# A change to a kernel

A Trainium2 kernel in raw Bass. Each change is traced through the code before it is run; then its result is given, and at the end why.

## The inputs

From the reference program:

~~~python
D_MODEL = 1024
BATCH = 1
SEQ = 256
DEPTH = 2
CTX_LEN = 256
GRID_W = 64
N_HEADS = 8
N_KV_HEADS = 2
HEAD_DIM = 64
ATTN_W = N_HEADS * HEAD_DIM
KV_W = N_KV_HEADS * HEAD_DIM
CONV_W = D_MODEL - ATTN_W
MIX_W = ATTN_W + CONV_W
IN_W = ATTN_W + 2 * KV_W + 2 * CONV_W
CONV_K = 31
D_FF = 2816
N_EXPERTS = 8
TOP_K = 2
Q_BLOCK = 128
ROPE_THETA = 10000.0
EPS = 1e-6
kernel_name = "hybrid_attn_conformer_moe_prefix_dit"
_drawn_inputs = setup_inputs
def setup_inputs(seed: int = 0) -> dict:
    key = jax.random.key(seed)
    ks = jax.random.split(key, 32)
    f32 = jnp.float32
    n_dense = (DEPTH + 1) // 2
    n_moe = DEPTH // 2
    def nrm(k, shape, scale):
        return jax.random.normal(k, shape, f32) * scale
    return dict(
        x=nrm(ks[0], (BATCH, SEQ, D_MODEL), 1.0),
        c=nrm(ks[1], (BATCH, D_MODEL), 1.0),
        ctx=nrm(ks[2], (BATCH, CTX_LEN, D_MODEL), 1.0),
        c_ctx=nrm(ks[3], (D_MODEL,), 1.0),
        w_ada=nrm(ks[4], (DEPTH, D_MODEL, 6 * D_MODEL), D_MODEL ** -0.5),
        b_ada=nrm(ks[5], (DEPTH, 6 * D_MODEL), 0.01),
        norm1_g=1.0 + nrm(ks[6], (DEPTH, D_MODEL), 0.01),
        w_in=nrm(ks[7], (DEPTH, D_MODEL, IN_W), D_MODEL ** -0.5),
        q_norm_g=1.0 + nrm(ks[8], (DEPTH, HEAD_DIM), 0.01),
        k_norm_g=1.0 + nrm(ks[9], (DEPTH, HEAD_DIM), 0.01),
        dw_w=nrm(ks[10], (DEPTH, CONV_K, CONV_W), CONV_K ** -0.5),
        dw_b=nrm(ks[11], (DEPTH, CONV_W), 0.01),
        conv_ln_g=1.0 + nrm(ks[12], (DEPTH, CONV_W), 0.01),
        conv_ln_b=nrm(ks[13], (DEPTH, CONV_W), 0.01),
        w_out=nrm(ks[14], (DEPTH, MIX_W, D_MODEL), MIX_W ** -0.5),
        norm2_g=1.0 + nrm(ks[15], (DEPTH, D_MODEL), 0.01),
        ffn_w1=nrm(ks[16], (n_dense, D_MODEL, D_FF), D_MODEL ** -0.5),
        ffn_w3=nrm(ks[17], (n_dense, D_MODEL, D_FF), D_MODEL ** -0.5),
        ffn_w2=nrm(ks[18], (n_dense, D_FF, D_MODEL), D_FF ** -0.5),
        router_w=nrm(ks[19], (n_moe, D_MODEL, N_EXPERTS), D_MODEL ** -0.5),
        router_b=nrm(ks[20], (n_moe, N_EXPERTS), 0.01),
        exp_w1=nrm(ks[21], (n_moe, N_EXPERTS, D_MODEL, D_FF), D_MODEL ** -0.5),
        exp_w3=nrm(ks[22], (n_moe, N_EXPERTS, D_MODEL, D_FF), D_MODEL ** -0.5),
        exp_w2=nrm(ks[23], (n_moe, N_EXPERTS, D_FF, D_MODEL), D_FF ** -0.5),
        final_g=1.0 + nrm(ks[24], (D_MODEL,), 0.01),
    )
def setup_inputs(seed=0):
    import zlib
    import numpy as np
    out = dict(_drawn_inputs(seed))
    spreads = {}
    factors = {'norm1_g': 8.0,
     'q_norm_g': 8.0,
     'k_norm_g': 8.0,
     'dw_b': 8.0,
     'conv_ln_g': 4.259,
     'conv_ln_b': 5.171,
     'router_b': 30.343,
     'final_g': 32.361,
     'norm2_g': 3.202}
    for name, (base, spread) in spreads.items():
        noise = np.random.default_rng([zlib.crc32(name.encode()), seed]).standard_normal(out[name].shape)
        drawn = base * np.exp(spread * noise) if base else spread * noise
        out[name] = __import__('jax').numpy.asarray(drawn.astype(out[name].dtype))
    for name, factor in factors.items():
        out[name] = (out[name] * factor).astype(out[name].dtype)
    return out
~~~

## The kernel

This version passes the check below. Parts that the changes do not touch are left out, as marked.

~~~python
from contextlib import ExitStack
import concourse.bass as bass
from concourse import mybir
ALU = mybir.AluOpType
ACT = mybir.ActivationFunctionType
F32 = mybir.dt.float32
F32R = mybir.dt.float32r
AX = mybir.AxisListType.X
P = 128
D = 1024
KT = D // P
S = 256
TT = 2 * S
# ... lines 14 to 21 left out
NE = 8
EPS = 1e-6
C = 128
ROUNDS = -(-S // C)
# ... lines 26 to 29 left out
TAIL = OFF[4] + SLOT
RING = TAIL + 3 * D
# ... lines 32 to 42 left out
TILES = [4, 4, 4, 4, 4, 2]
# ... lines 44 to 71 left out
def backbone(nc, t, out):
    with ExitStack() as ctx:
        def sb(name, cols, rows=P):
            return ctx.enter_context(nc.sbuf_tensor(name, [rows, cols], F32))
        def sem(name):
            return ctx.enter_context(nc.semaphore(name))
        def view(name, cols, base, at):
            return nc.alloc_sbuf_tensor_at(name, [P, cols], F32R, offset=base + 4 * at)
# ... lines 80 to 82 left out
        tail_r = view("tail_halves", RING - TAIL, ring_base, TAIL)
        xT_base = nc.sbuf_base
        xT = sb("xT", KT * TT)
        hT_base = nc.sbuf_base
        hT = sb("hT", KT * TT)
        hT_r = view("hT_halves", KT * TT, hT_base, 0)
# ... lines 89 to 94 stand in the diff
        dwt = sb("conv_weights", 248)
        rows = scr[:, 0:4 * P]
# ... lines 97 to 100 left out
        rw = sb("router_w", KT * NE)
        rb = sb("router_b", NE)
        att = sb("softmax_stats", 4 * 32)
# ... lines 104 to 106 left out
        gate_col = sb("gate_of_slot", 2)
# ... lines 108 to 111 left out
        bank = [ctx.enter_context(nc.psum_tensor(f"bank{i}", [P, 512], F32)) for i in range(8)]
        xv = xT[:, :].rearrange("p (c t) -> p c t", c=KT)
        hv = hT[:, :].rearrange("p (c t) -> p c t", c=KT)
# ... lines 115 to 118 left out
        ident = const("ident")
# ... lines 120 to 124 left out
        o = 3584 + 8 * (S + 2 * PAD)
        tmpA = [scr[:, o:o + 512], scr[:, o + 512:o + 1024]]
        rstd = scr[:, o + 1280:o + 1792]
        assert o + 1792 + 4 * P <= 8192
        acc = [ring[:, TAIL + i * 512:TAIL + (i + 1) * 512] for i in range(NC)]
# ... lines 130 to 149 stand in the diff
        def raw_unit(v):
            return ring[:, raw_at(v):raw_at(v) + UNIT]
# ... lines 152 to 172 left out
        once = {n: sem(n) for n in ["norm_mm", "norm_inv", "norm_spread", "ks_mm", "ks_ready", "v_mm", "v_ready", "conv3", "mean_mm"]}
        L = [{n: sem(f"{n}_{l}") for n in names} | once for l in range(2)]
        const_in, rows_in, x_in, vec_in = sem("const_in"), sem("rows_in"), sem("x_in"), sem("vec_in")
        vec_mm, vec_ready, xt_mm, xt_ready, silu_ready = (
            sem("vec_mm"), sem("vec_ready"), sem("xt_mm"), sem("xt_ready"), sem("silu_ready"))
        f_mm, f_silu, a_ready, y_mm, x2 = sem("f_mm"), sem("f_silu"), sem("a_ready"), sem("y_mm"), sem("x2")
        hi_ready, lo_ready, y_part = sem("hi_ready"), sem("lo_ready"), sem("y_part")
# ... lines 180 to 190 stand in the diff
            sem(n) for n in ["xf", "sqf", "sumf", "rootf", "invf", "outn", "stored"])
        norm_mm, norm_inv, norm_spread = once["norm_mm"], once["norm_inv"], once["norm_spread"]
        mod_mm, mod_row, mod_t, mod_done = sem("mod_mm"), sem("mod_row"), sem("mod_t"), sem("mod_done")
        filled = [sem(f"slot_filled_{s}") for s in range(SLOTS)]
        dve_chain = sem("dve_chain")
        most_ready = sem("most_ready")
        eps_ready = sem("eps_ready")
# ... lines 198 to 200 left out
        def slot(n, k, w, at=0, halves=False):
# ... lines 202 to 249 left out
        last = {}
# ... lines 251 to 285 left out
        def tap_order(l):
            if l == 0:
                order = [0] * 24 + [0, 1] * 7 + [1] * 10 + [1, 2] * 14 + [2, 3] * 17 + [3] * 14
            else:
                order = [0] * 15 + [0, 1] * 8 + [0, 1, 2] * 8 + [1, 2] * 15 + [2] * 8
# ... lines 291 to 296 left out
            assert all(d in (0, TAPS) for d in done)
            return steps
# ... lines 299 to 312 stand in the diff
        cv = comb[:, 0:2 * NE].rearrange("p (e n) -> p e n", n=2)
        def rounds(eng, body, end):
            assert ROUNDS == 2
# ... lines 316 to 326 left out
        def _(sp):
            sp.dma_start(rows[0:48, 0:P], t["b_ada"][0].rearrange("(a p) -> a p", p=P)).then_inc(rows_in, 16)
            sp.dma_start(rows[48:96, 0:P], t["b_ada"][1].rearrange("(a p) -> a p", p=P)).then_inc(rows_in, 16)
            sp.dma_start(rows[96:104, 0:P], t["c"].rearrange("b (a p) -> (b a) p", p=P)).then_inc(rows_in, 16)
            sp.dma_start(rows[104:112, 0:P], t["c_ctx"].rearrange("(a p) -> a p", p=P)).then_inc(rows_in, 16)
            sp.dma_start(rows[112:120, 0:P], t["final_g"].rearrange("(a p) -> a p", p=P)).then_inc(rows_in, 16)
# ... lines 333 to 384 left out
        def _(pe):
# ... lines 386 to 431 left out
            for l in range(2):
# ... lines 433 to 540 left out
                U = pairs(l)
# ... lines 542 to 544 left out
                def score(p):
                    c, qt, k0, sg = U[p]
# ... lines 547 to 551 left out
                    for hh in range(2):
                        key = qn[4] if c // 2 == hh else kswap
# ... lines 554 to 557 left out
                for st in range(len(U) + 2):
# ... lines 559 to 594 left out
                    if 0 <= p < len(U):
                        c, qt, k0, sg = U[p]
# ... lines 597 to 639 left out
                if l == 0:
                    pe.wait_ge(lo_ready, piece_count(1))
                    for k in range(KT):
                        pe.wait_ge(lo_ready, h_count(k))
                        for half in range(2):
                            b = bank[2 * half][:, :]
                            hi, lo = piece_hi[half][:, k, :], piece(half, True)[:, k, :]
# ... lines 647 to 651 left out
                    for n in range(1, NF):
# ... lines 653 to 656 left out
                        for half in range(2):
# ... lines 658 to 660 left out
                            for k in range(KT):
                                hi, lo = piece_hi[h % 2][:, k, :], piece(h, True)[:, k, :]
# ... lines 663 to 666 left out
                    def second_row(n, d):
                        b = bank[(d + 4) % 8][:, :]
                        hi = f2_hi[n % 2][:, d * P:(d + 1) * P]
                        lo = f2_row(n, True)[:, d * P:(d + 1) * P]
# ... lines 671 to 688 left out
                    for d in range(KT):
                        norm_stat(L[1]["sq1"], hv, d, TT)
            pe.wait_ge(rows_in, 16 * 12)
            pe.wait_ge(vec_in, 16 * 10)
            for k in range(KT):
                if k < 6:
# ... lines 695 to 710 stand in the diff
            mm(bank[5][:, NE:2 * NE], const("before"), mask[1], start=True, stop=False)
# ... lines 712 to 740 stand in the diff
                mm(ps, to, y_lo[:, half * 512:(half + 1) * 512], start=False, stop=True).then_inc(misc_mm, 1)
# ... lines 742 to 753 stand in the diff
                i.then_inc(misc_mm, 1)
            def experts(r):
# ... lines 756 to 760 left out
                def unit_first(g, m, part):
                    e, j = divmod(g, CH)
                    v = UNITS * r + H_UNIT[g, m, part]
                    kk = KT // halves(j)
                    hi = hi_unit(v).rearrange("p (k n) -> p k n", k=kk)
                    lo = lo_unit(v).rearrange("p (k n) -> p k n", k=kk)
                    ps = bank[2 * (g % 2) + m][0:C, 0:TILES[j] * P]
# ... lines 768 to 776 stand in the diff
                    pe.wait_ge(a_tlo, NG * r + g + 1)
                    if j == 0 and NE * r + e:
                        pe.wait_ge(yt_ready, 2 * (NE * r + e))
                    for part in range(halves(j)):
                        if j == 0 and part == 1:
# ... lines 782 to 787 stand in the diff
                        pe.wait_ge(unit_lo, v + 1)
                        for i_ in range(2):
                            q = 2 * part + i_
                            a, z = j == 0 and q == 0, j == CH - 1 and q == 1
                            for d in range(2):
                                ps = bank[4 + d][0:C, :]
                                cols = slice(d * 512, (d + 1) * 512)
                                mm(ps, aT_hi[:, q, :], hi[:, i_, cols], start=a, stop=False)
                                mm(ps, aT_lo[:, q, :], hi[:, i_, cols], start=False, stop=False)
                                i = mm(ps, aT_hi[:, q, :], lo[:, i_, cols], start=False, stop=z)
                        i.then_inc(unit_done, 1)
                def rows_at(e, pr):
                    if e:
# ... lines 801 to 808 stand in the diff
                        for part in range(halves(j)):
                            at = (j, m * halves(j) + part)
# ... lines 811 to 817 stand in the diff
                                rows_at(e, 0)
                            if at == (2, 1):
# ... lines 820 to 830 stand in the diff
                        second(g - 1)
                turn(NG - 1)
                second(NG - 1)
            def last_scatter(r, last):
                for pr in range(4):
# ... lines 836 to 838 left out
        def _(act):
# ... lines 840 to 849 left out
            act.dma_start(rb[:, :], t["router_b"][0:1, :].to_broadcast([P, NE])).then_inc(vec_in, 16)
# ... lines 851 to 853 left out
            def norm_root(number, T, done, ps=bank[4]):
                act.wait_ge(norm_mm, number)
                f(rstd[0:T // 4, 0:P], ps[0:T // 4, 0:P], ACT.Sqrt, bias=eps[0:T // 4, 0:1]).then_inc(done, 1)
# ... lines 857 to 903 left out
            for l in range(2):
# ... lines 905 to 963 left out
                U = pairs(l)
# ... lines 965 to 1004 left out
                for c in range(KT):
                    act.wait_ge(m["x1"], ns * (c + 1))
                    f(sq2[:, c, 0:TQ], xv[:, c, 0:TQ], ACT.Square).then_inc(m["sq2"], 1)
# ... lines 1008 to 1018 left out
                if l == 0:
                    for n in range(NF):
# ... lines 1021 to 1026 left out
                        f(aT[n], bank[n % 2][:, :], ACT.Silu).then_inc(f_silu, 1)
                        if n < NF - 1:
                            piece_halves(2 * n + 2)
# ... lines 1030 to 1038 stand in the diff
                for d in range(2):
# ... lines 1040 to 1053 stand in the diff
                    f(act_tok[:, 0:n], bank[2 * (g % 2)][0:C, 0:n], ACT.Silu).then_inc(a_silu, 1)
                def turned(g):
                    act.wait_ge(a_mm, NG * r + g + 1)
                    n = TILES[g % CH]
                    f(aT_hi[:, 0:n, :], bank[6][:, 0:n * C].rearrange("p (q t) -> p q t", q=n),
# ... lines 1059 to 1066 stand in the diff
                        for part in range(halves(j)):
                            at = (j, m * halves(j) + part)
                            if g and at[1] == 1:
                                turned(g - 1)
                            if e and at == (1, 1):
# ... lines 1072 to 1095 stand in the diff
                    for pr in range(4):
                        half, n = divmod(pr, 2)
                        act.wait_ge(xf, pr + 1)
                        f(hT[:, pr * 512:(pr + 1) * 512], ftok[:, n, half, :], ACT.Square,
                          accum_out=att[:, 2 * n + half:2 * n + half + 1]).then_inc(sqf, 1)
                    for n in range(2):
                        act.wait_ge(sumf, n + 1)
                        f(att[:, 6 + n:7 + n], att[:, 4 + n:5 + n], ACT.Sqrt, bias=eps[:, 0:1],
                          scale=1 / D).then_inc(rootf, 1)
            rounds(act, experts, last_rows)
        @block.vector
        def _(dve):
            chain = [0]
            def link(ins):
                chain[0] += 1
                ins.then_inc(dve_chain, 1)
                dve.wait_ge(dve_chain, chain[0])
            ts, tt, stt = dve.tensor_scalar, dve.tensor_tensor, dve.scalar_tensor_tensor
# ... lines 1114 to 1123 left out
            def scale(c, T, done):
                tt(hv[:, c, 0:T], xv[:, c, 0:T], bank[5][:, 0:T], ALU.mult).then_inc(done, 1)
            def residual(ps, l, c, gate, sg, done):
                x = xv[:, c, sg * S:(sg + 1) * S]
                stt(out=x, in0=ps[:, sg * S:(sg + 1) * S], scalar=mods[l][:, gate + c, sg:sg + 1],
                    in1=x, op0=ALU.mult, op1=ALU.add).then_inc(done, 1)
# ... lines 1130 to 1141 left out
            def modulation(l, b):
                turn = MOD_TURNS.index((l, b))
                dve.wait_ge(mod_t, turn + 1)
                lo = 16 * b
                bias = vec1[:, l * 48 + lo:l * 48 + lo + 16].rearrange("p (m v) -> p m v", v=1).to_broadcast([P, 16, 2])
                ps = bank[7][:, :].rearrange("p (m q) -> p m q", q=32)[:, :, 0:2]
# ... lines 1148 to 1157 left out
            for l in range(2):
# ... lines 1159 to 1243 left out
                U = pairs(l)
                for st in range(len(U) + 1):
# ... lines 1246 to 1258 left out
                    if st:
                        n = TT - U[st - 1][2] * P
                        for hh in range(2):
# ... lines 1262 to 1264 left out
                            pr = prob[2 * ((st - 1) % 2) + hh][:, 0:n]
# ... lines 1266 to 1284 left out
                for c in range(KT + 2):
                    if c < KT:
                        scale(c, TQ, m["scaled2"])
                    if l == 1 and c >= KT:
                        dve.wait_ge(m["scaled2"], c - 1)
                        h = hv[:, c - 2, 0:TQ]
                        ts(h, h, gains[1][1][:, c - 2, 0:1], mods[1][:, 24 + c - 2, 0:1],
                           ALU.mult, ALU.add).then_inc(h2_late, 1)
                    if l == 0 and c >= 2:
                        dve.wait_ge(hi_ready, h_count(c - 2))
                        tt(h_lo[c - 2], hv[:, c - 2, :], h_hi[c - 2].bitcast(F32), ALU.subtract).then_inc(lo_ready, 1)
                if l == 0:
                    for n in range(NF):
# ... lines 1298 to 1306 left out
                        tt(aT[n], aT[n], bank[2 + n % 2][:, :], ALU.mult).then_inc(a_ready, 1)
# ... lines 1308 to 1320 left out
            def both(a):
                return a.rearrange("p (v e) -> p v e", v=1).to_broadcast([P, 2, NE])
            lg, r1, s1, lg2, r2, s2, t1 = (rt[:, 16 * i:16 * i + 16].rearrange("p (n e) -> p n e", n=2)
                                           for i in range(7))
            m1, q1, m2, q2, dm, ed, den, g1, g2 = (per_token(i) for i in range(9))
# ... lines 1326 to 1334 stand in the diff
            link(dve.reduce_max(q1, r1, AX))
            link(tt(s1, r1, spread(q1), ALU.is_equal))
            link(stt(out=lg2, in0=s1, scalar=-3e38, in1=lg, op0=ALU.mult, op1=ALU.add))
            link(dve.reduce_max(m2, lg2, AX))
            link(tt(r2, lg2, spread(m2), ALU.is_equal))
            link(tt(r2, r2, rev, ALU.mult))
            link(dve.reduce_max(q2, r2, AX))
            link(tt(s2, r2, spread(q2), ALU.is_equal))
            tt(masks, s1, s2, ALU.add).then_inc(mask_ready, 1)
# ... lines 1344 to 1349 stand in the diff
            def gates():
                dve.wait_ge(ed_ready, 1)
                link(ts(den, ed, 1.0, None, ALU.add))
                link(dve.reciprocal(g1, den))
                link(tt(g2, ed, g1, ALU.mult))
                link(tt(t1, s1, spread(g1), ALU.mult))
                link(tt(r2, s2, spread(g2), ALU.mult))
                tt(cv.rearrange("p e n -> p n e"), r2, t1, ALU.add).then_inc(gate_ready, 1)
            def fullest():
                dve.wait_ge(pos_mm, 2)
                link(dve.reduce_max(den[:, 0:1], bank[4][:, 0:NE], AX))
# ... lines 1361 to 1367 stand in the diff
                        in1=gate_b[0:C, 2 * d:2 * d + 2, :], op0=ALU.mult, op1=ALU.mult).then_inc(yt_ready, 1)
            def rows_rest(e, r):
                for d in range(2):
                    dve.wait_ge(yh_ready, 2 * (NE * r + e) + d + 1)
                    cols = slice(d * 512, (d + 1) * 512)
# ... lines 1373 to 1394 stand in the diff
                    n = TILES[g % CH] * P
                    tt(act_tok[:, 0:n], act_tok[:, 0:n], bank[2 * (g % 2) + 1][0:C, 0:n], ALU.mult).then_inc(a_tok, 1)
                def turned(g):
                    dve.wait_ge(a_thi, NG * r + g + 1)
                    n = TILES[g % CH]
                    tt(aT_lo[:, 0:n, :], bank[6][:, 0:n * C].rearrange("p (q t) -> p q t", q=n),
                       aT_hi[:, 0:n, :].bitcast(F32), ALU.subtract).then_inc(a_tlo, 1)
# ... lines 1402 to 1424 stand in the diff
                        for part in range(halves(j)):
                            at = (j, m * halves(j) + part)
# ... lines 1427 to 1433 left out
                                rows_at(e, 1)
                            if at == (2, 2):
# ... lines 1436 to 1447 stand in the diff
                        for part in range(halves((g - 1) % CH)):
                            if j == 1 and part == 0:
                                rows_at(e, 0)
                            if j == 2 and part == 0:
                                rows_at(e, 3)
                            if e + r == 0 and j == 2 and part == 1:
                                gate_rows(0)
                            split_lo(UNITS * r + Y_UNIT[g - 1, part] + HIS - 2, UNITS * (r + 1))
                turned(NG - 1)
            def last_rows(r, last):
# ... lines 1458 to 1464 stand in the diff
                        tt(att[:, 4 + n:5 + n], att[:, 2 * n:2 * n + 1], att[:, 2 * n + 1:2 * n + 2],
                           ALU.add).then_inc(sumf, 1)
                    def inverse(n):
                        dve.wait_ge(rootf, n + 1)
                        dve.reciprocal(att[:, 8 + n:9 + n], att[:, 6 + n:7 + n]).then_inc(invf, 1)
# ... lines 1470 to 1477 stand in the diff
                    sum_of_squares(1)
                    dve.wait_ge(xf, 4)
                    dve.wait_ge(final_in, 16)
# ... lines 1481 to 1525 left out
~~~

## The check

Each version is built for the chip and then run in the instruction-level simulator with its race detector on. The run must end, and the outputs must be finite and agree with the reference within bounds. A version can fail by a data race, a semaphore race, a deadlock, NaN or inf, wrong values, a read of memory that it has not written, or a refusal by the build. The simulator fills memory that was never written with NaN and refuses most reads of bytes that still belong to an earlier tile.

## Change 1, to the kernel above

~~~diff
--- before.py
+++ after.py
@@ -89,6 +89,7 @@
         scr_base = nc.sbuf_base
         scr = sb("scratch", 8192)
         scr_r = view("scratch_halves", 8192, scr_base, 0)
+        con_base = nc.sbuf_base
         con = sb("constants", NCONST)
         vec1 = sb("vec1", 120)
         vec2 = sb("vec2", 56)
@@ -130,20 +131,25 @@
         tmpB = [ring[:, TAIL + 2048 + i * 512:TAIL + 2560 + i * 512] for i in range(2)]
         aT = [scr[:, i * 512:(i + 1) * 512] for i in range(16)] + \
              [ring[:, TAIL + i * 512:TAIL + (i + 1) * 512] for i in range(6)]
-        h2tok = scr[:, 0:2048].rearrange("p (n d) -> p n d", n=2)
+        rest_c = view("row_rest_constants", 512, con_base, P)
+        h2_hi = scr_r[:, 0:2048].rearrange("p (n d) -> p n d", n=2)
+        h2_lo = [[tail_r[:, 2048:2560], tail_r[:, 2560:3072]], [scr_r[:, 7680:8192], rest_c[:, :]]]
+        lgT = scr[0:NE, 4096:4096 + S]
         ftok = scr[:, 2048:4096].rearrange("p (n h d) -> p n h d", n=2, h=2)
         gate_b = xv[:, 0:4, 0:S]
-        final_b = xv[:, 4:8, 0:S]
+        final_b = xT[:, 2048:3072]
         y_hi = scr_r[0:C, 4096:5120]
         y_lo = scr_r[0:C, 5120:6144]
         y_tok = scr[0:C, 5120:6144]
         act_tok = scr[0:C, 6144:6656]
         aT_hi = scr_r[:, 6656:7168].rearrange("p (q t) -> p q t", q=4)
         aT_lo = scr_r[:, 7168:7680].rearrange("p (q t) -> p q t", q=4)
-        xg_hi = [hT_r[:, i * 2048:i * 2048 + 1024].rearrange("p (k t) -> p k t", k=KT) for i in range(2)]
-        xg_lo = [hT_r[:, i * 2048 + 1024:i * 2048 + 2048].rearrange("p (k t) -> p k t", k=KT) for i in range(2)]
+        xg = view("gathered_halves", 3 * 2048, xT_base, 2048)
+        xg_hi = [xg[:, i * 2048:i * 2048 + 1024].rearrange("p (k t) -> p k t", k=KT) for i in range(3)]
+        xg_lo = [xg[:, i * 2048 + 1024:i * 2048 + 2048].rearrange("p (k t) -> p k t", k=KT) for i in range(3)]
         xT_r = view("xT_halves", KT * TT, xT_base, 0)
-        sel = [xT[:, i * TT + S:(i + 1) * TT].rearrange("p (n t) -> p n t", n=2) for i in range(2)]
+        sel_r = [xT_r[:, n * TT + S:(n + 1) * TT] for n in range(2)]
+        sel = [xT[:, n * TT + S:(n + 1) * TT] for n in range(2)]
         selT = [xT_r[0:C, (2 + i) * TT + S:(3 + i) * TT] for i in range(2)]
         lo_r = [view(f"unit_lo_halves_{i}", UNIT, ring_base, raw_at(i)) for i in range(RAW)]
         hi_r = [view(f"unit_hi_halves_{i}", UNIT, ring_base, hi_at(i)) for i in range(HIS)]
@@ -180,11 +186,11 @@
         tok_mm, tok_ready, lg_mm, dm_ready, ed_ready, mask_ready, pos_mm, pos_ready = (
             sem(n) for n in ["tok_mm", "tok_ready", "lg_mm", "dm_ready", "ed_ready", "mask_ready",
                              "pos_mm", "pos_ready"])
-        h2_late, gate_ready, final_in = sem("h2_late"), sem("gate_ready"), sem("final_in")
+        h2_late, gate_ready, final_in, lg_ready = sem("h2_late"), sem("gate_ready"), sem("final_in"), sem("lg_ready")
         unit_in = [sem(f"unit_in_{i}") for i in range(RAW)]
         unit_hi, unit_lo, unit_done = sem("unit_hi"), sem("unit_lo"), sem("unit_done")
-        sel_ready, misc_mm, misc_hi, misc_free = (
-            sem(n) for n in ["sel_ready", "misc_mm", "misc_hi", "misc_free"])
+        sel_ready, misc_mm, misc_act, misc_dve, tok_rest = (
+            sem(n) for n in ["sel_ready", "misc_mm", "misc_act", "misc_dve", "tok_rest"])
         a_silu, a_tok, a_mm, a_thi, a_tlo = (sem(n) for n in ["a_silu", "a_tok", "a_mm", "a_thi", "a_tlo"])
         yt_ready, yh_ready, y_ready = sem("yt_ready"), sem("yh_ready"), sem("y_ready")
         xf, sqf, sumf, rootf, invf, outn, stored = (
@@ -299,14 +305,38 @@
         TAP_STEPS = [4 * TAPS, 3 * TAPS]
         TAPS_IN = [1, 5, 5, 5, 5, 5, 5]
         segs = [[0, 1], [0]]
-        STEPS = 7 * NE
-        FIRST = 6
-        def gather_step(e, r):
-            return STEPS * r + (FIRST if e + r else 0) + (7 * e - 4 if e else 0)
-        def scatter_step(e, r):
-            return STEPS * r + FIRST + (7 * e + 6 if e < NE - 1 else STEPS - 4)
-        def gather_bank(e, half):
-            return 6 if e == 0 and half else 7
+        def misc_steps():
+            order = []
+            for r in range(ROUNDS):
+                order += [(("gather", 0, i, r), 0) for i in range(8)] + [(("slots", 0, r), 0)]
+                for e in range(NE):
+                    if e:
+                        order += [(("scatter", e - 1, i, r), 1) for i in range(4)]
+                    elif r == 0:
+                        order += [(("rows", i), 1) for i in range(4)] + [(("gate", i), 1) for i in range(2)]
+                    if e % 2 and e < NE - 1:
+                        order += [(("gather", e + 1, i, r), 0) for i in range(8)]
+                    if e < NE - 1:
+                        order += [(("slots", e + 1, r), 0)]
+                order += [(("scatter", NE - 1, i, r), 1) for i in range(4)]
+            made, taken, count = {}, {}, [0, 0]
+            for n, (key, who) in enumerate(order):
+                made[key] = n + 1
+                taken[key] = tuple(count)
+                count[who] += 1
+            return made, taken
+        MISC_MM, MISC_BEFORE = misc_steps()
+        def gather_bank(e, i):
+            return [7, 6, 5, 1][i % 4] if e == 0 else 7
+        def chunk(i):
+            return i // 2 % 2, 4 * (i // 4) + 2 * (i % 2)
+        def place(e):
+            return (e + 1) % 3
+        def pair_places(e):
+            return (place(e), place(e + 1)) if place(e) < place(e + 1) else (place(e + 1), place(e))
+        def column(e):
+            a = e - e % 2
+            return C * ((e % 2) ^ (place(a) > place(a + 1)))
         def scatter_bank(e, pr):
             return [7, 6, 0, 1][pr] if e == NE - 1 else 7
         pv = posm[:, 0:2 * NE].rearrange("p (e n) -> p e n", n=2)
@@ -695,16 +725,20 @@
                     pe.wait_ge(L[1]["h2_ready"], k + 1)
                 else:
                     pe.wait_ge(h2_late, k - 5)
-                for n in range(2):
-                    i = mm(bank[4 + 2 * n][:, 0:NE], hv[:, k, n * P:(n + 1) * P],
-                           rw[:, k * NE:(k + 1) * NE], start=(k == 0), stop=(k == KT - 1))
+                i = mm(bank[4][0:NE, 0:S], rw[:, k * NE:(k + 1) * NE], hv[:, k, 0:S], start=(k == 0), stop=(k == KT - 1))
             i.then_inc(lg_mm, 1)
-            for b in range(4):
+            def rows_turned(b):
                 for c in range(4):
-                    k = (b % 2) * 4 + c
-                    i = pe.transpose(bank[b][:, c * P:(c + 1) * P],
-                                     hv[:, k, (b // 2) * P:(b // 2 + 1) * P], ident)
+                    k = (b // 2) * 4 + c
+                    i = pe.transpose(bank[b][:, c * P:(c + 1) * P], hv[:, k, (b % 2) * P:(b % 2 + 1) * P], ident)
                 i.then_inc(tok_mm, 1)
+            rows_turned(0)
+            pe.wait_ge(lg_ready, 1)
+            for n in range(2):
+                i = pe.transpose(bank[6][:, n * NE:(n + 1) * NE], lgT[:, n * P:(n + 1) * P], ident[0:NE, 0:NE])
+            i.then_inc(lg_mm, 1)
+            for b in range(1, 4):
+                rows_turned(b)
             pe.wait_ge(mask_ready, 1)
             mask = [small[:, 0:NE], small[:, NE:2 * NE]]
             mm(bank[5][:, 0:NE], const("before"), mask[0], start=True, stop=True)
@@ -712,29 +746,41 @@
             mm(bank[5][:, NE:2 * NE], const("ones"), mask[0], start=False, stop=True).then_inc(pos_mm, 1)
             mm(bank[4][:, 0:NE], const("ones"), mask[0], start=True, stop=False)
             mm(bank[4][:, 0:NE], const("ones"), mask[1], start=False, stop=True).then_inc(pos_mm, 1)
-            pe.wait_ge(tok_ready, 4)
-            pe.wait_ge(pos_ready, 1)
-            def gather(e, r, half):
-                pe.wait_ge(sel_ready, NE * r + e + 1)
-                pe.wait_ge(misc_free, gather_step(e, r) + (half if e else 0))
-                for c in range(4):
-                    k = half * 4 + c
+            def bank_free(key):
+                by_act, by_dve = MISC_BEFORE[key]
+                if by_act:
+                    pe.wait_ge(misc_act, by_act)
+                if by_dve:
+                    pe.wait_ge(misc_dve, by_dve)
+            def gather(e, r, i_):
+                v, k0 = chunk(i_)
+                pe.wait_ge(sel_ready, (NE * r + e) // 2 + 1)
+                if e == 0 and r == 0:
+                    pe.wait_ge(tok_rest if v else tok_ready, k0 // 4 * 2 + 2)
+                if e or i_ >= 4:
+                    bank_free(("gather", e, i_ - 3 if e == 0 else i_, r))
+                else:
+                    bank_free(("gather", 0, 0, r))
+                ps = bank[gather_bank(e, i_)]
+                for c in range(2):
+                    k = k0 + c
                     for n in range(2):
-                        i = mm(bank[gather_bank(e, half)][:, c * C:(c + 1) * C], h2tok[:, n, k * P:(k + 1) * P],
-                               sel[e % 2][:, n, :], start=(n == 0), stop=(n == 1))
+                        rows_ = h2_lo[n][k // 4][:, (k % 4) * P:(k % 4 + 1) * P] if v else h2_hi[:, n, k * P:(k + 1) * P]
+                        i = mm(ps[:, c * S:(c + 1) * S], rows_, sel_r[n], start=(n == 0), stop=(n == 1))
                 i.then_inc(misc_mm, 1)
             def slots_of_tokens(e, r):
-                pe.wait_ge(misc_free, gather_step(e, r) + 2)
+                bank_free(("slots", e, r))
                 pe.wait_ge(gate_ready, 1)
+                own = slice(column(e), column(e) + C)
                 for n in range(2):
-                    pe.transpose(bank[7][0:C, n * P:(n + 1) * P], sel[e % 2][:, n, :], ident)
+                    pe.transpose(bank[7][0:C, n * P:(n + 1) * P], sel[n][:, own], ident)
                 for n in range(2):
-                    i = mm(bank[7][0:C, S:S + 1], sel[e % 2][:, n, :], cv[:, e, n:n + 1], start=(n == 0), stop=(n == 1))
+                    i = mm(bank[7][0:C, S:S + 1], sel[n][:, own], cv[:, e, n:n + 1], start=(n == 0), stop=(n == 1))
                 i.then_inc(misc_mm, 1)
             def scatter(e, r, pr):
                 half, n = divmod(pr, 2)
                 pe.wait_ge(y_ready, 2 * (NE * r + e) + half + 1)
-                pe.wait_ge(misc_free, scatter_step(e, r) + (pr if e < NE - 1 else 0))
+                bank_free(("scatter", e, pr if e < NE - 1 else 0, r))
                 ps = bank[scatter_bank(e, pr)][:, :]
                 to = selT[e % 2][:, n * P:(n + 1) * P]
                 mm(ps, to, y_hi[:, half * 512:(half + 1) * 512], start=True, stop=False)
@@ -742,12 +788,12 @@
             def residual_rows(pr):
                 half, n = divmod(pr, 2)
                 pe.wait_ge(L[1]["x1"], KT)
-                pe.wait_ge(misc_free, 3 + pr)
+                bank_free(("rows", pr))
                 for c in range(4):
                     i = pe.transpose(bank[7][:, c * P:(c + 1) * P], xv[:, 4 * half + c, n * P:(n + 1) * P], ident)
                 i.then_inc(misc_mm, 1)
             def gate_rows(half):
-                pe.wait_ge(misc_free, 7 + half)
+                bank_free(("gate", half))
                 for c in range(4):
                     i = mm(bank[7][:, c * P:(c + 1) * P],
                            mods[1][:, 40 + 4 * half + c, 0:1].to_broadcast([P, P]), ident, start=True, stop=True)
@@ -768,9 +814,9 @@
                     pe.wait_ge(unit_lo, v + 1)
                     for q in range(kk):
                         k = part * kk + q
-                        mm(ps, xg_hi[e % 2][:, k, :], hi[:, q, :], start=(k == 0), stop=False)
-                        mm(ps, xg_lo[e % 2][:, k, :], hi[:, q, :], start=False, stop=False)
-                        i = mm(ps, xg_hi[e % 2][:, k, :], lo[:, q, :], start=False, stop=(k == KT - 1))
+                        mm(ps, xg_hi[place(e)][:, k, :], hi[:, q, :], start=(k == 0), stop=False)
+                        mm(ps, xg_lo[place(e)][:, k, :], hi[:, q, :], start=False, stop=False)
+                        i = mm(ps, xg_hi[place(e)][:, k, :], lo[:, q, :], start=False, stop=(k == KT - 1))
                     i.then_inc(unit_done, 1)
                 def second(g):
                     e, j = divmod(g, CH)
@@ -782,6 +828,10 @@
                             rows_at(e, 1)
                         if e + r == 0 and j == 1:
                             gate_rows(part)
+                        if e % 2 and e < NE - 1 and j == 1 and part == 1:
+                            gather(e + 1, r, 0)
+                        if e % 2 and e < NE - 1 and j == 2:
+                            gather(e + 1, r, 5 + part)
                         v = UNITS * r + Y_UNIT[g, part]
                         hi = hi_unit(v).rearrange("p (q n) -> p q n", q=2)
                         lo = lo_unit(v).rearrange("p (q n) -> p q n", q=2)
@@ -801,8 +851,8 @@
                         scatter(e - 1, r, pr)
                     elif r == 0:
                         residual_rows(pr)
-                gather(0, r, 0)
-                gather(0, r, 1)
+                for i_ in range(8):
+                    gather(0, r, i_)
                 for g in range(NG):
                     e, j = divmod(g, CH)
                     for m in range(2):
@@ -811,7 +861,7 @@
                             if at[1] == 0 and g:
                                 turn(g - 1)
                             if at in [(0, 0), (0, 1)]:
-                                pe.wait_ge(misc_free, gather_step(e, r) + 1 + at[1])
+                                pe.wait_ge(misc_act, MISC_BEFORE["gather", e - e % 2, 4 * at[1] + 3, r][0] + 1)
                             if at == (0, 2) and e == 0:
                                 slots_of_tokens(0, r)
                             if at == (1, 3):
@@ -820,11 +870,11 @@
                                 rows_at(e, 2)
                             if at == (2, 3):
                                 rows_at(e, 3)
-                            if e < NE - 1 and at == (3, 0):
-                                gather(e + 1, r, 0)
-                            if e < NE - 1 and at == (3, 2):
-                                gather(e + 1, r, 1)
-                            if e < NE - 1 and at == (4, 0):
+                            if e % 2 and e < NE - 1 and at[0] == 3:
+                                gather(e + 1, r, 1 + at[1])
+                            if e % 2 and e < NE - 1 and at == (4, 0):
+                                gather(e + 1, r, 7)
+                            if e < NE - 1 and at == (4, 2):
                                 slots_of_tokens(e + 1, r)
                             unit_first(g, m, part)
                     if g:
@@ -1030,9 +1080,11 @@
                             piece_halves(2 * n + 3)
                     for n in range(2, NF):
                         second_halves(n)
+            act.wait_ge(lg_mm, 1)
+            f(lgT, bank[4][0:NE, 0:S], ACT.Copy).then_inc(lg_ready, 1)
             for b in range(4):
                 act.wait_ge(tok_mm, b + 1)
-                f(scr[:, b * 512:(b + 1) * 512], bank[b][:, :], ACT.Copy).then_inc(tok_ready, 1)
+                f(h2_hi[:, b % 2, (b // 2) * 512:(b // 2 + 1) * 512], bank[b][:, :], ACT.Copy).then_inc(tok_ready, 1)
             act.wait_ge(dm_ready, 1)
             f(rt[:, 122:124], rt[:, 120:122], ACT.Exp).then_inc(ed_ready, 1)
             def rows_out(e, r):
@@ -1040,14 +1092,17 @@
                     act.wait_ge(yt_ready, 2 * (NE * r + e) + d + 1)
                     f(y_hi[:, d * 512:(d + 1) * 512], y_tok[:, d * 512:(d + 1) * 512], ACT.Copy).then_inc(yh_ready, 1)
             def experts(r):
-                def gathered(e, half):
-                    act.wait_ge(misc_mm, gather_step(e, r) + half + 1)
-                    f(xg_hi[e % 2][:, 4 * half:4 * half + 4, :], bank[gather_bank(e, half)][:, :].rearrange("p (k t) -> p k t", k=4),
-                      ACT.Copy).then_inc(misc_hi, 1)
+                def gathered(e, i_):
+                    act.wait_ge(misc_mm, MISC_MM["gather", e, i_, r])
+                    v, k0 = chunk(i_)
+                    a, b = pair_places(e)
+                    to = xg[:, :].rearrange("p (b v k t) -> p b v k t", b=3, v=2, k=KT)[:, a:b + 1:b - a, v, k0:k0 + 2, :]
+                    f(to, bank[gather_bank(e, i_)][:, :].rearrange("p (k b t) -> p b k t", k=2, b=2),
+                      ACT.Copy).then_inc(misc_act, 1)
                 def slots(e):
-                    act.wait_ge(misc_mm, gather_step(e, r) + 3)
+                    act.wait_ge(misc_mm, MISC_MM["slots", e, r])
                     f(selT[e % 2], bank[7][0:C, 0:S], ACT.Copy)
-                    f(gate_col[:, e % 2:e % 2 + 1], bank[7][0:C, S:S + 1], ACT.Copy).then_inc(misc_free, 1)
+                    f(gate_col[:, e % 2:e % 2 + 1], bank[7][0:C, S:S + 1], ACT.Copy).then_inc(misc_act, 1)
                 def gated(g):
                     act.wait_ge(unit_done, UNITS * r + H_UNIT[g, 1, 0])
                     n = TILES[g % CH] * P
@@ -1059,8 +1114,8 @@
                       ACT.Copy).then_inc(a_thi, 1)
                 for v in range(0 if r else HIS - 1, HIS - 1):
                     split_hi(UNITS * r + v, UNITS * (r + 1))
-                gathered(0, 0)
-                gathered(0, 1)
+                for i_ in range(8):
+                    gathered(0, i_)
                 for g in range(NG):
                     e, j = divmod(g, CH)
                     for m in range(2):
@@ -1072,24 +1127,23 @@
                                 rows_out(e - 1, r)
                             if e == 0 and at == (0, 2):
                                 slots(0)
-                            if e + r == 0 and at == (3, 0):
-                                act.wait_ge(misc_mm, 7)
-                                act.dma_start(final_b, t["final_g"].rearrange("(a c t) -> a c t", a=1, c=4)
-                                              .to_broadcast([P, 4, S])).then_inc(final_in, 16)
-                            if m == 1 and part == 0:
-                                gated(g)
-                            if e < NE - 1 and at == (3, 1):
-                                gathered(e + 1, 0)
-                            if e < NE - 1 and at == (3, 3):
-                                gathered(e + 1, 1)
-                            if e < NE - 1 and at == (4, 1):
+                            if e % 2 and e < NE - 1 and at[0] == 3:
+                                gathered(e + 1, at[1])
+                            if e % 2 and e < NE - 1 and at in [(4, 0), (4, 1)]:
+                                gathered(e + 1, 6 + at[1])
+                            if e < NE - 1 and at == (4, 3):
                                 slots(e + 1)
                             split_hi(UNITS * r + H_UNIT[g, m, part] + HIS - 1, UNITS * (r + 1))
                     if g:
                         for part in range(halves((g - 1) % CH)):
+                            if e % 2 and e < NE - 1 and j == 3:
+                                gathered(e + 1, 4 + part)
                             split_hi(UNITS * r + Y_UNIT[g - 1, part] + HIS - 1, UNITS * (r + 1))
                 turned(NG - 1)
             def last_rows(r, last):
+                if last:
+                    act.dma_start(final_b, t["final_g"].rearrange("(a d) -> a d", a=1).to_broadcast([P, D])
+                                  ).then_inc(final_in, 16)
                 root_table(4 + r)
                 rows_out(NE - 1, r)
                 if last:
@@ -1326,9 +1380,8 @@
             rev = both(con[:, REV:REV + NE])
             masks = small[:, 0:2 * NE].rearrange("p (n e) -> p n e", n=2)
             counts = bank[5][:, 0:2 * NE].rearrange("p (n e) -> p n e", n=2)
-            dve.wait_ge(lg_mm, 1)
-            for n in range(2):
-                link(tt(lg[:, n, :], bank[4 + 2 * n][:, 0:NE], rb[:, :], ALU.add))
+            dve.wait_ge(lg_mm, 2)
+            link(tt(lg, bank[6][:, 0:2 * NE].rearrange("p (n e) -> p n e", n=2), both(rb[:, :]), ALU.add))
             link(dve.reduce_max(m1, lg, AX))
             link(tt(r1, lg, spread(m1), ALU.is_equal))
             link(tt(r1, r1, rev, ALU.mult))
@@ -1344,6 +1397,12 @@
             tt(dm, m2, m1, ALU.subtract).then_inc(dm_ready, 1)
             dve.wait_ge(mask_ready, 1)
             link(ts(lg2, masks, -BIG, BIG, ALU.mult, ALU.add))
+            def rows_rest_of(b):
+                dve.wait_ge(tok_ready, b + 1)
+                n, half = b % 2, b // 2
+                tt(h2_lo[n][half], bank[b][:, :], h2_hi[:, n, half * 512:(half + 1) * 512].bitcast(F32),
+                   ALU.subtract).then_inc(tok_rest, 1)
+            rows_rest_of(0)
             dve.wait_ge(pos_mm, 1)
             tt(pv.rearrange("p e n -> p n e"), counts, lg2, ALU.add).then_inc(pos_ready, 1)
             dve.wait_ge(pos_ready, 1)
@@ -1361,7 +1420,7 @@
                 dve.tensor_copy(most[:, :], den[:, 0:1]).then_inc(most_ready, 1)
             def rows_scaled(e, r):
                 dve.wait_ge(unit_done, UNITS * r + Y_UNIT[CH * e + CH - 1, 0] + 1)
-                dve.wait_ge(misc_free, gather_step(e, r) + 3)
+                dve.wait_ge(misc_act, MISC_BEFORE["slots", e, r][0] + 1)
                 for d in range(2):
                     stt(out=y_tok[:, d * 512:(d + 1) * 512].rearrange("p (a t) -> p a t", a=2),
                         in0=bank[4 + d][0:C, :].rearrange("p (a t) -> p a t", a=2), scalar=gate_col[:, e % 2:e % 2 + 1],
@@ -1373,22 +1432,20 @@
                     tt(y_lo[:, cols], y_tok[:, cols], y_hi[:, cols].bitcast(F32), ALU.subtract).then_inc(y_ready, 1)
             def add(e, r, pr, done):
                 half, n = divmod(pr, 2)
-                dve.wait_ge(misc_mm, scatter_step(e, r) + pr + 1)
+                dve.wait_ge(misc_mm, MISC_MM["scatter", e, pr, r])
                 dst = ftok[:, n, half, :]
                 tt(dst, dst, bank[scatter_bank(e, pr)][:, :], ALU.add).then_inc(done, 1)
             def experts(r):
                 def select(e):
-                    if NE * r + e >= 2:
-                        dve.wait_ge(misc_mm, gather_step(e - 2, r) + 3 if e >= 2 else gather_step(NE - 2 + e, r - 1) + 3)
+                    if e:
+                        dve.wait_ge(misc_mm, MISC_MM["slots", e - 1, r])
+                    elif r:
+                        dve.wait_ge(misc_mm, MISC_MM["slots", NE - 1, r - 1])
                     iota = con[:, IOTA + r * C:IOTA + (r + 1) * C]
                     for n in range(2):
-                        i = ts(sel[e % 2][:, n, :], iota, pv[:, e, n:n + 1], None, ALU.is_equal)
+                        for i_ in (e, e + 1):
+                            i = ts(sel_r[n][:, column(i_):column(i_) + C], iota, pv[:, i_, n:n + 1], None, ALU.is_equal)
                     i.then_inc(sel_ready, 1)
-                def gathered(e, half):
-                    dve.wait_ge(misc_hi, 2 * (NE * r + e) + half + 1)
-                    ks = slice(4 * half, 4 * half + 4)
-                    tt(xg_lo[e % 2][:, ks, :], bank[gather_bank(e, half)][:, :].rearrange("p (k t) -> p k t", k=4),
-                       xg_hi[e % 2][:, ks, :].bitcast(F32), ALU.subtract).then_inc(misc_free, 1)
                 def gated(g):
                     dve.wait_ge(a_silu, NG * r + g + 1)
                     dve.wait_ge(unit_done, UNITS * r + H_UNIT[g, 1, halves(g % CH) - 1] + 1)
@@ -1402,23 +1459,22 @@
                 def rows_at(e, pr):
                     half, n = divmod(pr, 2)
                     if e:
-                        add(e - 1, r, pr, misc_free)
+                        add(e - 1, r, pr, misc_dve)
                     elif r == 0:
-                        dve.wait_ge(misc_mm, 3 + pr + 1)
-                        dve.tensor_copy(ftok[:, n, half, :], bank[7][:, :]).then_inc(misc_free, 1)
+                        dve.wait_ge(misc_mm, MISC_MM["rows", pr])
+                        dve.tensor_copy(ftok[:, n, half, :], bank[7][:, :]).then_inc(misc_dve, 1)
                 def gate_rows(half):
-                    dve.wait_ge(misc_mm, 7 + half + 1)
+                    dve.wait_ge(misc_mm, MISC_MM["gate", half])
                     dve.tensor_copy(gate_b[:, 2 * half:2 * half + 2, :],
-                                    bank[7][:, :].rearrange("p (a t) -> p a t", a=2)).then_inc(misc_free, 1)
+                                    bank[7][:, :].rearrange("p (a t) -> p a t", a=2)).then_inc(misc_dve, 1)
                 select(0)
                 if r == 0:
+                    for b in range(1, 4):
+                        rows_rest_of(b)
                     gates()
+                    fullest()
                 for v in range(3 if r == 0 else 0, HIS - 2):
                     split_lo(UNITS * r + v, UNITS * (r + 1))
-                gathered(0, 0)
-                gathered(0, 1)
-                if r == 0:
-                    fullest()
                 for g in range(NG):
                     e, j = divmod(g, CH)
                     for m in range(2):
@@ -1436,12 +1492,8 @@
                                 rows_at(e, 2)
                             if e + r == 0 and at == (3, 0):
                                 gate_rows(1)
-                            if e < NE - 1 and at == (2, 2):
+                            if e % 2 and e < NE - 1 and at == (2, 3):
                                 select(e + 1)
-                            if e < NE - 1 and at == (3, 1):
-                                gathered(e + 1, 0)
-                            if e < NE - 1 and at == (3, 3):
-                                gathered(e + 1, 1)
                             split_lo(UNITS * r + H_UNIT[g, m, part] + HIS - 2, UNITS * (r + 1))
                     gated(g)
                     if g:
@@ -1458,7 +1510,7 @@
                 rows_scaled(NE - 1, r)
                 rows_rest(NE - 1, r)
                 for pr in range(4):
-                    add(NE - 1, r, pr, xf if last else misc_free)
+                    add(NE - 1, r, pr, xf if last else misc_dve)
                 if last:
                     def sum_of_squares(n):
                         dve.wait_ge(sqf, 3 + n)
@@ -1470,8 +1522,8 @@
                     def rows_normalised(n):
                         dve.wait_ge(invf, n + 1)
                         for half in range(2):
-                            row = ftok[:, n, half, :].rearrange("p (a t) -> p a t", a=2)
-                            stt(out=row, in0=row, scalar=att[:, 8 + n:9 + n], in1=final_b[:, 2 * half:2 * half + 2, :],
+                            row = ftok[:, n, half, :]
+                            stt(out=row, in0=row, scalar=att[:, 8 + n:9 + n], in1=final_b[:, half * 512:(half + 1) * 512],
                                 op0=ALU.mult, op1=ALU.mult).then_inc(outn, 1)
                     sum_of_squares(0)
                     inverse(0)
~~~

### Trace

1. The hunks, in the diff's order.
 - Bases: `con_base` is added.
 - Views: `h2tok` becomes `h2_hi` (scratch 0:2048) and `h2_lo` (tail 2048:3072, scratch 7680:8192, `rest_c` at constants 128:640). `lgT` is scratch rows 0:8, 4096:4352. `final_b` moves to xT 2048:3072. `xg` has three places of 2048 columns from xT 2048. `sel` and `sel_r` are one 256-column pair.
 - Semaphores: `misc_hi` and `misc_free` go; `misc_act`, `misc_dve`, `tok_rest` and `lg_ready` come.
 - Counts: `misc_steps` makes `MISC_MM` and `MISC_BEFORE`. `gather_bank` is rewritten, and `chunk`, `place`, `pair_places` and `column` are new.
 - PE: transposed router logits (banks 4, 6), `rows_turned`, eight gather chunks per pair (banks 7, 6, 5, 1 for e = 0, otherwise 7), `bank_free` waits, new gather positions.
 - ACT: `lgT` copy, `h2_hi` copies, pairwise `gathered`, slots on `misc_act`. The middle block of the expert loop is rewritten, and the `final_b` DMA goes to `last_rows`.
 - DVE: logits from bank 6, `rows_rest_of`, pairwise `select`. `gathered` is removed, and `rows_at` and `gate_rows` count on `misc_dve`.

2. Router logits. `mm(bank[4][0:NE, 0:S], rw..., hv[:, k, 0:S])` gives [8, 256], and ACT copies it to `lgT` after `lg_mm` 1. PE waits `lg_ready` 1 and transposes [8, 128] to [128, 8] twice into bank 6, then `lg_mm` reaches 2. DVE waits for 2. The second use of bank 4 (`const("ones")`) is issued after the `lg_ready` wait, so ACT's read has ended. This closes.

3. Row halves. ACT writes half `b // 2`, token block `b % 2`, matching `rows_turned`. Gather chunk i = 3 is v = 1, k0 = 2, and writes bank 1. It waits `tok_rest` ≥ 2, so `rows_rest_of(0)` and `(1)` are finished, bank 1's DVE read included. Chunks with k0 ≥ 4 wait for 4. This is ordered.

4. Could `rest_c` destroy live constants? `rows_rest_of(3)` writes constants 128:640 after `tok_ready` 4 and after the earlier `pos_mm` 1 wait. The `pos_mm` 2 wait is in `fullest()`, which now follows. If `ones` lay in 128:640, the bank 4 count matmuls could still be reading it. The column table (offsets of `before`, `ones`, IOTA) is left out, so nothing is established. Whether units cover the tail is equally unseen.

5. Places and columns. Experts 0 to 7 get places 1, 2, 0, 1, 2, 0, 1, 2. Pair (4, 5) gives `pair_places` (0, 2). `column(4)` = 128 and `column(5)` = 0, so bank block 0 holds expert 5 and goes to place 0, its own. The other pairs have columns 0 and 128 in rising place order. Pair (2, 3) overwrites places 0 and 1 while expert 1 uses place 2. ACT's write follows a `misc_mm` count raised after expert 0's matmuls, and the Trainium skill's TensorE page has MATMULs complete in program order. No overlap remains.

6. PE order against `misc_steps`, r = 0. The chunks 0 to 7 have steps 1 to 8 and `slots` 0 has 9. Then come `rows` 10 to 13, `gate` 14 and 15, and `slots` 1 at 16. For e = 1 come scatters 17 to 20, gather(2) 21 to 28 and slots(2) 29. PE issues chunk 0 in `second` of j = 1 part 1, chunks 1 to 4 at (3, 0) to (3, 3), 5 and 6 in `second` of j = 2, 7 at (4, 0), and slots at (4, 2). The orders agree.

7. Round change. For r = 1, `bank_free(("gather", 0, 0, 1))` demands all ACT and DVE releases of round 0, the last scatters in banks 7, 6, 0 and 1 included. For r = 0, chunk 4 waits `misc_act` ≥ 1, so bank 7 has been read, and chunk 7 waits for 4. Before expert 0 writes bank 1 at m = 1, position (0, 1) waits for `misc_act` ≥ 8. Bank reuse closes there.

8. `select(e + 1)` for odd e waits `MISC_MM["slots", e]`, the last reader of the old pair, and `sel_ready` counts four per round. Gather of e = 2 waits for 2, and e = 0 with r = 1 waits for 5. Counts agree.

9. ACT's expert loop, the rewritten block. The removed lines include `if m == 1 and part == 0:` followed by `gated(g)`. The added lines in their place are `gathered(e + 1, at[1])`, `gathered(e + 1, 6 + at[1])`, the condition `at == (4, 3)` over `slots(e + 1)` and, in the later loop, `gathered(e + 1, 4 + part)`. Is `gated(g)` called elsewhere on ACT? From `if g and at[1] == 1: turned(g - 1)` through `rows_out`, `slots(0)`, the gathers and `split_hi`, to `turned(NG - 1)`, every line is printed and no call remains. ACT's `def gated` is now dead code.

10. What depended on it? ACT's `gated` held the wait on `unit_done` for `H_UNIT[g, 1, 0]` and the instruction `f(act_tok[:, 0:n], bank[2 * (g % 2)]..., ACT.Silu).then_inc(a_silu, 1)`. No other printed instruction raises `a_silu`; the layer-0 Silu raises `f_silu`. DVE's `gated` is unchanged, still called for every g, and begins with `dve.wait_ge(a_silu, NG * r + g + 1)`.

11. First trip, r = 0, g = 0. DVE waits `a_silu` ≥ 1 while the value stays 0. DVE's queue is in order, so `a_tok`, and every later `split_lo`, never come. `turned(0)` on ACT waits `a_mm` ≥ 1. That comes from PE's turn of the `act_tok` made by DVE's `gated(0)`. PE runs dry at the latest on `unit_lo`. ACT then stops at (1, 1) in `turned(0)`. No engine can move DVE.

12. Remaining places. `final_b` in `last_rows` is place 0, whose last user is expert 5. DVE waits `final_in` 16 before reading it. This part is never reached.

13. Weighing: the missing ACT `gated(g)` starves `a_silu` on every schedule at the first expert tile, with both ends in printed lines. The constants question in step 4 would come slightly earlier, but it rests on an offset not printed. The forecast is a hang: DVE waits for ever on `a_silu` ≥ 1, with ACT and PE behind it.

Verdict before the run: it deadlocks (chance of passing: 2 in 100).

### Result

The version read memory that it had not written, or went out of bounds.

~~~text
RuntimeError: Attempt to read data for sbuf tensor xT (id: 13) accessed memory that's potentially conflicting with
  - xT_halves_59 (line 79, 
~~~

## Trying a fix

The message, cut after "(line 79,", refuses a read through xT of bytes that belong to xT_halves_59, the view behind `xT_r`. Change 1 made `select` write the selection through `sel_r` (`xT_r`), columns 256:512 and 768:1024, while `slots_of_tokens` still reads those bytes through `sel`, cut from `xT`. The first such read is PE's, in `slots_of_tokens` at (0, 2) of expert 0. The repair reads through the view that wrote: `sel_r[n][:, own].bitcast(F32)` at both uses, as `xg_hi` was read; writing through `sel` would break the gathers. `gate_b`, `selT` and `final_b` each keep one owner. That read comes before the hang of steps 9 to 11 can stop the run, so ACT's dropped `gated(g)` must return too.

~~~diff
--- before.py
+++ after.py
@@ -150,5 +150,4 @@
         xT_r = view("xT_halves", KT * TT, xT_base, 0)
         sel_r = [xT_r[:, n * TT + S:(n + 1) * TT] for n in range(2)]
-        sel = [xT[:, n * TT + S:(n + 1) * TT] for n in range(2)]
         selT = [xT_r[0:C, (2 + i) * TT + S:(3 + i) * TT] for i in range(2)]
         lo_r = [view(f"unit_lo_halves_{i}", UNIT, ring_base, raw_at(i)) for i in range(RAW)]
@@ -774,7 +773,7 @@
                 own = slice(column(e), column(e) + C)
                 for n in range(2):
-                    pe.transpose(bank[7][0:C, n * P:(n + 1) * P], sel[n][:, own], ident)
+                    pe.transpose(bank[7][0:C, n * P:(n + 1) * P], sel_r[n][:, own].bitcast(F32), ident)
                 for n in range(2):
-                    i = mm(bank[7][0:C, S:S + 1], sel[n][:, own], cv[:, e, n:n + 1], start=(n == 0), stop=(n == 1))
+                    i = mm(bank[7][0:C, S:S + 1], sel_r[n][:, own].bitcast(F32), cv[:, e, n:n + 1], start=(n == 0), stop=(n == 1))
                 i.then_inc(misc_mm, 1)
             def scatter(e, r, pr):
@@ -1128,4 +1127,6 @@
                             if e == 0 and at == (0, 2):
                                 slots(0)
+                            if m == 1 and part == 0:
+                                gated(g)
                             if e % 2 and e < NE - 1 and at[0] == 3:
                                 gathered(e + 1, at[1])
~~~

The selection is now written and read through one tensor, and its zeros and ones are exact in either type. ACT raises `a_silu` once per tile again; at (3, 2) it waits only for PE's units of m = 0, which need chunks 0 and 1, already copied. The remaining risk is the left-out table behind `rest_c`: a constant in 128:640 read later would be refused. A hidden race or tolerance miss is possible, but the counts recounted close. Chance of passing: 77 in 100.

The patched version passed the check.

The run confirms that the two repairs, the reads through `sel_r` and the restored `gated(g)`, pass together; neither was tested alone, and the patched version was not run on a chip. The two changed reads take the same bytes through the name that wrote them, so they meet the simulator's rule without altering the computation. The restored `gated(g)` cures the hang, though no run reached that hang. The patch takes back no part of what the change set out to do.

## Why change 1 failed

The rule comes from the message: the simulator refuses most reads through one tensor name of bytes last written through an overlapping one. Before the change, `select`, `gather` and `slots_of_tokens` all used `sel` under `xT`. For this fault only the checker objects: PE's `sel_ready` wait in `gather` precedes the read. The dropped `gated(g)` breaks another rule: a wait needs some instruction that raises its count. A chip would hang there too (not run).

The trace in hindsight. Step 8 went wrong by omission. It checked the waits and counts of `select` but never compared the name written, `sel_r[n]`, with the name read, `sel[n][:, own]`. Step 1 listed `sel` and `sel_r` together without asking which one each user takes. The diff prints both definitions, the changed `ts(sel_r[n]...)` and the readers.

Steps 9 to 11 found a real second fault by reading, and the patched version restores `gated(g)`. The trace never placed it against `slots_of_tokens(0, r)` at (0, 2). That call needs the first gathers, `gate_ready` and early units, and none of the printed waits for these needs `a_silu`. DVE passes `gates()` and its first `split_lo` calls before its own `gated(0)`.

Step 13's forecast and the verdict, that the run ends in the hang, are false: the refused read stops it earlier. The counts recomputed for steps 3 and 5 to 8 hold.

To carry over. When a change moves a buffer's writes to an overlapping tensor of another name, whatever its dtype, list every remaining reader and check that each reads through that same tensor or a bitcast of it. When two faults are certain, place both in issue order before naming the first.
